# A change to a kernel

A Trainium2 kernel in Tile. Each change is traced through the code before it is run; then its result is given, and at the end why.

## The inputs

From the reference program:

~~~python
D_MODEL = 1024
BATCH = 1
SEQ = 256
DEPTH = 2
DEC_BATCH = 8
DEC_SEQ = 16
PAST_LEN = 128
CHUNK = 64
Q_BLOCK = 128
N_EVEN = (DEPTH + 1) // 2
N_ODD = DEPTH // 2
EPS = 1e-5
ROPE_THETA = 10000.0
N_MOD = 9
D_FF = ((8 * D_MODEL // 3 + 127) // 128) * 128
A_HEAD_DIM = 64
A_HEADS = D_MODEL // (4 * A_HEAD_DIM)
A_V_DIM = 2 * A_HEAD_DIM
A_SCALE = A_HEAD_DIM ** -0.5
MLA_HEADS = D_MODEL // 256
MLA_NOPE = 128
MLA_ROPE = 64
MLA_V = 128
MLA_Q_RANK = 3 * D_MODEL // 8
MLA_KV_RANK = D_MODEL // 4
MLA_SCALE = (MLA_NOPE + MLA_ROPE) ** -0.5
AB_IN = 2 * A_HEADS * 2 * A_HEAD_DIM + A_HEADS * A_V_DIM + MLA_Q_RANK + MLA_KV_RANK + MLA_ROPE
AB_OUT = A_HEADS * A_V_DIM + MLA_HEADS * MLA_V
C_HEAD_DIM = 64
C_HEADS = D_MODEL // C_HEAD_DIM
C_SCALE = C_HEAD_DIM ** -0.5
C_PAST_CHUNKS = 8
C_BAND_PAST = C_PAST_CHUNKS * CHUNK
C_BAND = C_BAND_PAST + CHUNK
REL_CLIP = 128
kernel_name = 'hybrid_streaming_encoder_step'
~~~

The reference program's inputs, by name, type and shape:

~~~text
x_prompt: float32 [1, 256, 1024]
x_sample: float32 [8, 16, 1024]
cache_a_k: float32 [1, 8, 128, 4, 2, 64]
cache_a_v: float32 [1, 8, 128, 4, 128]
cache_mla_latent: float32 [1, 8, 128, 256]
cache_mla_krope: float32 [1, 8, 128, 64]
cache_c_k: float32 [1, 8, 128, 16, 64]
cache_c_v: float32 [1, 8, 128, 16, 64]
c_prompt: float32 [1, 1024]
c_sample: float32 [8, 1024]
ada_w: float32 [2, 1024, 9216]
ada_b: float32 [2, 9216]
norm_g: float32 [2, 3, 1024]
ffn_w_in: float32 [2, 2, 1024, 5632]
ffn_w_out: float32 [2, 2, 2816, 1024]
ab_w_in: float32 [1, 1024, 2240]
a_lambda: float32 [1, 4, 64]
a_subln_g: float32 [1, 128]
mla_q_norm_g: float32 [1, 384]
mla_w_uq: float32 [1, 384, 768]
mla_kv_norm_g: float32 [1, 256]
mla_w_ukv: float32 [1, 256, 1024]
ab_w_out: float32 [1, 1024, 1024]
c_w_in: float32 [1, 1024, 3072]
c_rel_bias: float32 [1, 16, 257]
c_w_out: float32 [1, 1024, 1024]
final_norm_g: float32 [1024]
~~~

## The kernel

This version passes the check below. Parts that the changes do not touch are left out, as marked.

~~~python
import math
from contextlib import ExitStack
import concourse.bass as bass
import concourse.tile as tile
from concourse import mybir
from concourse._compat import with_exitstack
F32 = mybir.dt.float32
F32R = mybir.dt.float32r
BF16 = mybir.dt.bfloat16
AF = mybir.ActivationFunctionType
ALU = mybir.AluOpType
AX = mybir.AxisListType
PSUM = bass.MemoryType.PSUM
DRAM = bass.MemoryType.DRAM
D = 1024
KD = 8
NP = 256
NS = 8
LS = 16
NT = 384
# ... lines 21 to 23 left out
LK = PAST + LS
# ... lines 25 to 30 left out
WA, NPA, NSA = 4, 2, 3
WC, NPC, NSC = 4, 2, 3
class Weave:
    def __init__(self, width, ahead=1):
        self.width, self.ahead = width, ahead
        self.queue, self.live, self.done = [], [], set()
        self.turn = 0
        self.left = 0
    def add(self, make, stages, tag=None, need=(), load=None):
        self.queue.append([make, stages, tag, need, load])
        self.left += stages
    def fill(self):
        i = 0
        while len(self.live) < self.width and i < len(self.queue):
            make, stages, tag, need, load = self.queue[i]
            if all(n in self.done for n in need):
                self.queue.pop(i)
                arg = load() if load else None
                self.live.append([make(arg) if load else make(), tag])
# ... lines 50 to 55 left out
    def step(self, n=1):
        for _ in range(n):
# ... lines 58 to 63 left out
            try:
                next(gen)
                self.turn += 1
            except StopIteration:
                self.left += 1
                self.live.pop(self.turn)
                if tag:
                    self.done.add(tag)
    def pace(self, slots):
        self.step(-(-self.left // max(slots, 1)))
    def over(self, slots):
        count = iter(range(slots, 0, -1))
        return lambda: self.pace(next(count, 1))
    def until(self, *tags):
        for tag in tags:
            while tag not in self.done:
# ... lines 80 to 86 left out
def kernel_body(
    ctx: ExitStack, tc: tile.TileContext,
    x_prompt, x_sample, cache_a_k, cache_a_v, cache_mla_latent, cache_mla_krope,
    cache_c_k, cache_c_v, c_prompt, c_sample, ada_w, ada_b, norm_g, ffn_w_in, ffn_w_out,
# ... lines 91 to 94 left out
):
    nc = tc.nc
    pe, act, dve, pool, sp = nc.tensor, nc.scalar, nc.vector, nc.gpsimd, nc.sync
# ... lines 98 to 109 left out
    cst = ctx.enter_context(tc.tile_pool(name="cst", bufs=1))
    hpool = ctx.enter_context(tc.tile_pool(name="hpool", bufs=1))
    rawp = ctx.enter_context(tc.tile_pool(name="rawp", bufs=4))
    unitp = ctx.enter_context(tc.tile_pool(name="unitp", bufs=3))
    adap = ctx.enter_context(tc.tile_pool(name="adap", bufs=4))
    tmp = ctx.enter_context(tc.tile_pool(name="tmp", bufs=2))
    small = ctx.enter_context(tc.tile_pool(name="small", bufs=6))
    psum = ctx.enter_context(tc.tile_pool(name="psum", bufs=8, space=PSUM))
    N_UNITS, N_ADA, N_EXTRA = 3, 4, 4
    PR, SA = slice(0, NP), slice(NP, NT)
    BANKS = {"d": 4, "b": 3, "ada": 1}
    def bank(tag="b"):
        return psum.tile([128, 512], F32, tag=tag, name="bank", bufs=BANKS[tag])
    def seqs(ap):
        return ap.rearrange("p (s j) -> p s j", j=LS)
    ident = cst.tile([128, 128], F32, name="ident")
    act.dma_start(out=ident, in_=ident_in)
    ones = cst.tile([128, 128], F32, name="ones")
    dve.memset(ones, 1.0)
    epst = cst.tile([128, 1], F32, name="epst")
    dve.memset(epst, EPS)
    scT = cst.tile([128, KD, 32], F32, name="scT")
    dve.memset(scT, 0.0)
    adabT = cst.tile([128, 2, 72], F32, name="adabT")
    ngT = cst.tile([128, 56], F32, name="ngT")
    xT = [cst.tile([128, NT], F32, name=f"xT{d}") for d in range(KD)]
    modT = [cst.tile([128, 72, 9], F32, name=f"modT{l}") for l in range(2)]
    class Stream:
# ... lines 138 to 144 stand in the diff
        def dma(self):
            view = self.units[self.nd]
            t = rawp.tile(list(view.shape), F32, tag="raw", name="raw")
            sp.dma_start(out=t, in_=view)
            self.tiles.append(t)
            self.nd += 1
        def split(self):
            src = self.tiles.pop(0)
            h = unitp.tile(src.shape, F32R, tag="wh", name="wh")
            lo = unitp.tile(src.shape, F32R, tag="wl", name="wl")
            act.copy(out=h, in_=src)
            dve.tensor_tensor(out=lo, in0=src, in1=h.bitcast(F32), op=ALU.subtract)
            self.parts[self.ns] = (h, lo)
            self.ns += 1
            while len(self.tiles) < self.depth and self.nd < len(self.units):
                self.dma()
        def ahead(self, held=0):
            while self.ns < min(self.nu - held + N_UNITS, len(self.units)):
                self.split()
        def next(self, held=0):
            self.ahead(held)
            u = self.parts.pop(self.nu)
            self.nu += 1
            return u
    stream = Stream()
    def krows(w):
        return w.rearrange("(k p) f -> p k f", p=128)
    def add_cols(w, c0):
        for k0 in (0, 4):
            stream.add(krows(w)[:, k0:k0 + 4, c0:c0 + 256])
    EARLY = 3
    K_ROWS = ((0, 4), (4, 4), (8, 4), (12, 4), (16, 3), (19, 3))
# ... lines 177 to 185 stand in the diff
        for p in range(3):
            for k0, nk in K_ROWS:
                stream.add(w[:, k0:k0 + nk, p * 256:(p + 1) * 256])
        for d in (6, 7):
            for k0, nk in ((0, 8), (8, 8), (16, 6)):
                stream.add(w[:, k0:k0 + nk, d * 128:(d + 1) * 128])
        if final:
            for k0, nk in K_ROWS:
                stream.add(w[:, k0:k0 + nk, 768:1024])
    def add_tok(w, c0, n):
        for k0 in range(0, KD, 2):
            stream.add(krows(w)[:, k0:k0 + 2, c0:c0 + n])
    def add_out(w, parts):
        for ks in parts:
            for c0 in (0, 512):
                for k0 in ks:
                    stream.add(krows(w)[:, k0:k0 + 2, c0:c0 + 512])
    AB_PARTS = ((4,), (6,), (0, 2))
    C_PARTS = ((0, 2), (4, 6))
    add_ffn(0, 0, EARLY)
    for c0, n in ((1920, 320), (1536, 384), (0, 512), (512, 512), (1024, 512)):
        add_tok(ab_w_in[0], c0, n)
# ... lines 208 to 210 left out
    for t in range(4):
        for part in range(3):
            add_cols(c_w_in[0], part * D + t * 256)
# ... lines 214 to 216 left out
        (wh, wl), (xh, xl) = w, x
# ... lines 218 to 221 left out
    ADA_STEPS, ADA_BATCH = KD + 3, 4
    class Ada:
        def __init__(self):
            self.loads = [(l, m, k) for l, m in ADA for k in range(KD)]
            self.n = 0
            self.tiles = []
# ... lines 228 to 230 left out
        def load(self, pl=None, tag=None):
            l, m, k = self.loads[self.n]
            t = (pl or adap).tile([128, D], F32, tag=tag or "ada", name="ada")
            sp.dma_start(out=t, in_=ada_w[l][k * 128:(k + 1) * 128, m * D:(m + 1) * D])
            self.tiles.append((t, pl))
            self.n += 1
        def ahead(self):
            while self.n < len(self.loads):
                pl = self.extra if self.n // KD <= self.last and self.n % 2 else None
                if sum(p is pl for _, p in self.tiles) >= (N_EXTRA if pl else self.cap):
                    return
                self.load(pl)
        def run(self):
            for l, m in ADA:
                ps, due = None, []
                for k in range(KD):
                    due.append(k)
                    if len(due) >= min(ADA_BATCH, len(self.tiles)) or k == KD - 1:
                        ps = ps or bank("ada")
                        for kk in due:
                            t, _ = self.tiles.pop(0)
                            for g in range(4):
                                pe.matmul(out=ps[32 * g:32 * g + 32, 0:256], lhsT=scT[:, kk, :], rhs=t[:, g * 256:(g + 1) * 256],
                                          start=(kk == 0), stop=(kk == KD - 1), tile_position=(0, 32 * g))
                            self.ahead()
                        due = []
                    yield
                mrow = tmp.tile([128, 256], F32, tag="mrow", name="mrow", bufs=1)
                act.copy(out=mrow, in_=ps[:, 0:256])
                yield
                pt = ps[:, 256:512]
                for b in range(2):
                    pe.transpose(out=pt[:, b * 128:(b + 1) * 128], in_=mrow[:, b * 128:(b + 1) * 128], identity=ident)
                yield
                bias = adabT[:, l, m * 8:m * 8 + 8]
                for b in range(2):
                    dve.tensor_tensor(out=modT[l][:, m * 8:m * 8 + 8, :].rearrange("p (g b) s -> p b g s", b=2)[:, b],
                                      in0=pt[:, b * 128:(b + 1) * 128].rearrange("p (g s) -> p g s", s=32)[:, :, 0:9],
                                      in1=bias.rearrange("p (g b) -> p b g", b=2)[:, b].unsqueeze(2).to_broadcast([128, 4, 9]), op=ALU.add)
                self.finish(l, m, 0, KD)
                yield
        def finish(self, l, m, d, n):
            rows = modT[l][:, m * 8 + d:m * 8 + d + n, :]
            if m in (1, 4, 7):
                c = (l * 3 + m // 3) * 8 + d
                dve.tensor_scalar(out=rows, in0=rows, scalar1=1.0, scalar2=None, op0=ALU.add)
# ... lines 277 to 313 stand in the diff
                    return
                next(self.it)
                self.pos += 1
        def upto(self, l, m):
            self.limit = ADA_STEPS * (ADA.index((l, m)) + 1)
        def until(self, l, m):
            end = ADA_STEPS * (ADA.index((l, m)) + 1)
            self.limit = max(self.limit, end)
            self.step(end - self.pos)
    ada = Ada()
    def rstd_of(ss, n, dim):
        std = small.tile([128, n], F32, tag="std", name="std")
        act.activation(out=std, in_=ss, func=AF.Sqrt, scale=1.0 / dim, bias=epst)
        rs = small.tile([128, n], F32, tag="rstd", name="rstd")
        dve.reciprocal(out=rs, in_=std)
        return rs
    def warm(x):
        act.activation(out=small.tile([128, 1], F32, tag="warm", name="warm"), in_=x[:, NT - 1:NT], func=AF.Sqrt, scale=0.0, bias=epst)
    hT = [[None] * KD, [None] * KD]
    def new_h(d):
        for i in range(2):
            hT[i][d] = hpool.tile([128, NT], F32R, tag=f"h{i}{d}", name=f"h{i}{d}")
    class Norm:
        def __init__(self, l, j):
            self.mod = modT[l] if l is not None else None
# ... lines 339 to 341 left out
            self.xs = {}
        def full(self, d):
            sq = tmp.tile([128, NT], F32, tag="sq", name="sq", bufs=3)
            act.activation(out=sq, in_=xT[d], func=AF.Square)
            if self.acc is None:
                self.acc = tmp.tile([128, NT], F32, tag="acc", name="acc", bufs=1)
# ... lines 348 to 350 left out
            self.scale_s(d)
        def tail(self, d):
            sq = tmp.tile([128, NT], F32, tag="sq", name="sq", bufs=3)
            for tok in (PR, SA):
                act.activation(out=sq[:, tok], in_=xT[d][:, tok], func=AF.Square)
            self.late.append(sq)
            self.scale_s(d)
        def scale_s(self, d):
            if self.mod is not None:
                g1 = self.mod[:, (self.m0 + 1) * 8 + d, 1:9].unsqueeze(2).to_broadcast([128, NS, LS])
                self.xs[d] = tmp.tile([128, 128], F32, tag=f"xs{d}", name="xs", bufs=1)
                dve.tensor_tensor(out=seqs(self.xs[d]), in0=seqs(xT[d][:, SA]), in1=g1, op=ALU.mult)
        def sums(self, blocks):
            ps = bank()
            parts = [self.acc] + self.late
            for i, b in enumerate(blocks):
                for k, sq in enumerate(parts):
                    pe.matmul(out=ps[:, i:i + 1], lhsT=sq[:, b * 128:(b + 1) * 128], rhs=ones[:, 0:1], start=(k == 0), stop=(k == len(parts) - 1))
            return rstd_of(ps[:, 0:len(blocks)], len(blocks), D)
        def spread(self, rs):
            dg = tmp.tile([128, 3, 128], F32, tag="dg", name="dg", bufs=1)
            for b in range(3):
                if b == 2:
                    act.activation(out=dg[:, b, :], in_=ident, func=AF.Copy, scale=rs[:, b:b + 1])
                else:
                    dve.tensor_scalar(out=dg[:, b, :], in0=ident, scalar1=rs[:, b:b + 1], scalar2=None, op0=ALU.mult)
            self.bc = bank()
            pe.matmul(out=self.bc[:, 0:NT], lhsT=ones, rhs=dg.rearrange("p b c -> p (b c)"), start=True, stop=True)
            self.bs = tmp.tile([128, 128], F32, tag="bs", name="bs", bufs=1)
            act.copy(out=self.bs, in_=self.bc[:, SA])
        def h(self, ds=range(KD)):
            for d in ds:
                new_h(d)
                self.h_prompt(d, self.bc)
                self.h_sample(d, self.bs)
        def h_prompt(self, d, bc):
            g1 = self.mod[:, (self.m0 + 1) * 8 + d, 0:1]
            sh = self.mod[:, self.m0 * 8 + d, 0:1]
            u = tmp.tile([128, NP], F32, tag="up", name="up", bufs=2)
            dve.scalar_tensor_tensor(out=u, in0=bc[:, 0:NP], scalar=g1, in1=xT[d][:, PR], op0=ALU.mult, op1=ALU.mult)
            h, lo = hT[0][d][:, PR], hT[1][d][:, PR]
            act.activation(out=h, in_=u, func=AF.Identity, bias=sh, scale=1.0)
            dve.scalar_tensor_tensor(out=lo, in0=u, scalar=sh, in1=h.bitcast(F32), op0=ALU.add, op1=ALU.subtract)
        def h_sample(self, d, bs):
            sh = self.mod[:, self.m0 * 8 + d, 1:9].unsqueeze(2).to_broadcast([128, NS, LS])
            u = tmp.tile([128, 128], F32, tag="us", name="us", bufs=4)
            pool.tensor_tensor(out=u, in0=self.xs[d], in1=bs, op=ALU.mult)
            dve.tensor_tensor(out=seqs(u), in0=seqs(u), in1=sh, op=ALU.add)
            h, lo = hT[0][d][:, SA], hT[1][d][:, SA]
            act.copy(out=h, in_=u)
            pool.tensor_tensor(out=lo, in0=u, in1=h.bitcast(F32), op=ALU.subtract)
        def fill(self):
            pass
    def gate_p(l, mod, d, y):
        x = xT[d][:, PR]
        dve.scalar_tensor_tensor(out=x, in0=y[:, PR], scalar=modT[l][:, mod * 8 + d, 0:1], in1=x, op0=ALU.mult, op1=ALU.add)
    def gate_s(l, mod, d, y):
        x = xT[d][:, SA]
        g = modT[l][:, mod * 8 + d, 1:9].unsqueeze(2).to_broadcast([128, NS, LS])
        t = tmp.tile([128, 128], F32, tag="gt", name="gt")
        dve.tensor_tensor(out=seqs(t), in0=seqs(y[:, SA]), in1=g, op=ALU.mult)
        dve.tensor_tensor(out=x, in0=t, in1=x, op=ALU.add)
    def close(l, mod, ds, ys, norm):
        for d, y in zip(ds, ys):
            gate_p(l, mod, d, y)
            gate_s(l, mod, d, y)
            norm.tail(d)
        norm.spread(norm.sums(range(3)))
        norm.h()
        ada.upto(*norm.filled)
        ada.step(ADA_STEPS)
    def feature_part(banks, k0, slot=None):
        w = stream.next()
        n = w[0].shape[1]
        for kk in range(n):
            k = k0 + kk
            for mi in range(2):
                ms, out = slice(mi * 128, (mi + 1) * 128), banks[mi][:, 0:NT]
                pe.matmul(out=out, lhsT=w[0][:, kk, ms], rhs=hT[0][k], start=(k == 0), stop=False)
                pe.matmul(out=out, lhsT=w[1][:, kk, ms], rhs=hT[0][k], start=False, stop=False)
            if slot and (n == 2 or kk % 2):
                slot()
        for kk in range(n):
            k = k0 + kk
            for mi in range(2):
                pe.matmul(out=banks[mi][:, 0:NT], lhsT=w[0][:, kk, mi * 128:(mi + 1) * 128], rhs=hT[1][k], start=False, stop=(k == KD - 1))
    def feature_group(slot=None):
        banks = [bank("d"), bank("d")]
        for k0 in (0, 4):
            feature_part(banks, k0, slot)
        return banks
    def ffn(l, i, gate_mod, nxt, closing=None, early=(), side=iter(())):
        with ExitStack() as es:
            fp = es.enter_context(tc.tile_pool(name="ffn", bufs=1))
            ft = es.enter_context(tc.tile_pool(name="fft", bufs=2))
            if closing is None:
                ada.extra, ada.last = es.enter_context(tc.tile_pool(name="ffx", bufs=N_EXTRA)), ADA.index(nxt.filled)
            ah = [fp.tile([128, NT], F32R, name=f"ah{k}") for k in range(KF)]
            al = [fp.tile([128, NT], F32R, name=f"al{k}") for k in range(KF)]
            early = list(early)
            for p in range(11):
                if p >= 2:
                    next(side, None)
                g = early.pop(0) if early else feature_group()
                s = []
                for mi in range(2):
                    s.append(ft.tile([128, NT], F32, tag="s", name="s"))
                    act.activation(out=s[mi], in_=g[mi][:, 0:NT], func=AF.Silu)
                ada.step()
                u = early.pop(0) if early else feature_group()
                for mi in range(2):
                    k = 2 * p + mi
                    a = ft.tile([128, NT], F32, tag="a", name="a")
                    dve.tensor_tensor(out=a, in0=s[mi], in1=u[mi][:, 0:NT], op=ALU.mult)
                    act.copy(out=ah[k], in_=a)
                    dve.tensor_tensor(out=al[k], in0=a, in1=ah[k].bitcast(F32), op=ALU.subtract)
# ... lines 467 to 469 left out
            for p in range(3):
                y = [bank("d"), bank("d")]
                k0 = 0
                while k0 < KF:
                    w = stream.next()
                    n = w[0].shape[1]
                    for mi in range(2):
                        for kk in range(n):
                            k = k0 + kk
                            prod3(y[mi][:, 0:NT], [t[:, kk, mi * 128:(mi + 1) * 128] for t in w], (ah[k], al[k]), k == 0, k == KF - 1)
                    k0 += n
# ... lines 481 to 490 left out
            for d in (6, 7):
                y = bank("d")
                k0 = 0
                for _ in range(3):
                    w = stream.next()
                    n = w[0].shape[1]
                    for kk in range(n):
                        k = k0 + kk
                        prod3(y[:, 0:NT], [t[:, kk, :] for t in w], (ah[k], al[k]), k == 0, k == KF - 1)
                    k0 += n
# ... lines 501 to 503 left out
                if d == 6:
# ... lines 505 to 508 left out
                    warm(xT[6])
            close(l, gate_mod, [7], [y], nxt)
            ada.extra = None
    def out_product(y, c, ks, units):
        n = len(ks)
        for i in range(n):
            for j in range(2):
                k, w = ks[i] + j, units[i]
                prod3(y[:, 0:NT], [t[:, j, c:c + 128] for t in w], (hT[0][k], hT[1][k]), i == 0 and j == 0, j == 1 and i == n - 1)
    def out_half(l, ks, d0, mod, slot, done=None, left=None):
        units = [stream.next(i) for i in range(len(ks))]
        for d in range(d0, d0 + 4, 2):
            y = [bank("d"), bank("d")]
            for mi in range(2):
                out_product(y[mi], (d - d0 + mi) * 128, ks, units)
                slot()
# ... lines 525 to 527 left out
            for mi in range(2):
                gate_p(l, mod, d + mi, y[mi])
                gate_s(l, mod, d + mi, y[mi])
                if done:
                    done(d + mi)
    def out_part(l, ks, mod, slot):
        for d0 in (0, 4):
            out_half(l, ks, d0, mod, slot)
    def last_out(l, ks, mod, nxt):
# ... lines 537 to 539 left out
        warm(xT[3])
# ... lines 541 to 543 left out
    def split_h(d, src):
        new_h(d)
        act.copy(out=hT[0][d], in_=src)
        dve.tensor_tensor(out=hT[1][d], in0=src, in1=hT[0][d].bitcast(F32), op=ALU.subtract)
    def token_chunk(n, weave, slots):
        ps = [bank("d") for _ in range(3)]
        for ui in range(4):
            w = stream.next()
            for kk in range(2):
                k = 2 * ui + kk
                for b in range(3):
                    bs = slice(b * 128, (b + 1) * 128)
# ... lines 556 to 560 left out
    def token_cols(slot):
        ps = [bank("d") for _ in range(3)]
        for half in range(2):
            w = stream.next()
            for kk in range(4):
                k = 4 * half + kk
                for b in range(3):
                    bs = slice(b * 128, (b + 1) * 128)
# ... lines 569 to 573 left out
        sp.dma_start(out=prompt[b * 128:(b + 1) * 128, :] if b < 2 else sample, in_=src)
# ... lines 575 to 579 left out
    def soft_rows(S, regions, scale, P, n_rows=128):
# ... lines 581 to 595 left out
    def pt_prompt(P, pl):
        ps = bank()
        transposes(ps, [(P[:, i * 128:(i + 1) * 128], 128) for i in range(3)])
        pt = pl.tile([128, NT], F32, tag="pt", name="pt")
        act.copy(out=pt, in_=ps[:, 0:NT])
        return pt
    def pv_prompt(out, pt, v):
        ps = bank()
# ... lines 604 to 607 left out
    def ab_mixer(nxt):
        with ExitStack() as es:
            one = es.enter_context(tc.tile_pool(name="ab1", bufs=1))
            two = es.enter_context(tc.tile_pool(name="ab2", bufs=2))
# ... lines 612 to 732 left out
            def b_prompt(h):
# ... lines 734 to 739 left out
                P = two.tile([128, NT], F32, tag="P0", name="P")
# ... lines 741 to 743 left out
                pt = pt_prompt(P, two)
# ... lines 745 to 759 left out
                cl = adap.tile([128, 2, 320], F32, tag="ada", name="cl")
# ... lines 761 to 763 left out
            def b_sample(s2):
# ... lines 765 to 769 left out
                for i in range(2):
# ... lines 771 to 774 left out
                    c0 = NP + (2 * s2 + i) * LS
# ... lines 776 to 787 left out
                P = two.tile([128, LK], F32, tag="P0", name="Ps")
# ... lines 789 to 795 left out
                pt = two.tile([128, 2, 128], F32, tag="pt", name="pts")
# ... lines 797 to 843 left out
            def a_prompt(h):
# ... lines 845 to 853 left out
                P = twoa.tile([128, 2, NT], F32, tag="P2", name="P2", bufs=NPA)
# ... lines 855 to 862 left out
                pt = pt_prompt(P[:, 0, :], two)
# ... lines 864 to 872 left out
            def a_sample(s2, hf, kv):
                aqb, akT, av = at["aqb"], at["akT"], at["av"]
                c0 = NP + 2 * s2 * LS
# ... lines 876 to 886 left out
                P = twoa.tile([128, LK], F32, tag="Ps", name="Ps", bufs=NSA)
# ... lines 888 to 896 left out
                pt = twoa.tile([128, 2, 128], F32, tag="pts", name="pts", bufs=NSA)
# ... lines 898 to 914 left out
            def a_norm(hf):
# ... lines 916 to 924 left out
                for h in range(2):
# ... lines 926 to 932 left out
                    bc = bank()
                    pe.matmul(out=bc[:, 0:NT], lhsT=ones, rhs=dg.rearrange("p b c -> p (b c)"), start=True, stop=True)
                    o = twoa.tile([128, NT], F32, tag="on", name="on")
# ... lines 936 to 983 left out
            for ci, (gen, name) in enumerate(((aq_gen, "aq"), (ak_gen, "ak"))):
                ps = token_chunk(512, weave, 24 - 8 * ci)
                if ci == 0:
                    weave.until(*bqn_t, *bqr_t, "ql")
                    at["aqT"] = one.tile([128, 4, NP], F32, tag="cqT", name="aqT")
                    at["aqb"] = one.tile([128, 4, NS, 32], F32, tag="wukT", name="aqb")
# ... lines 990 to 1005 left out
            for b in range(3):
                (act.copy if b != 1 else dve.tensor_copy)(out=av[:, b, :], in_=ps[b])
                rows_out(av[:, b, :], a_v_p, a_v_s, b)
            weave.add(b_up, 4, "bu", [f"bs{i}" for i in range(4)])
# ... lines 1010 to 1013 left out
            twoa = es.enter_context(tc.tile_pool(name="aba2", bufs=2))
# ... lines 1015 to 1028 left out
            slot = weave.over(16)
            for ks in AB_PARTS[:2]:
                out_part(0, ks, 5, slot)
# ... lines 1032 to 1035 left out
    def toeplitz():
        e = tmp.tile([128, 384], F32, tag="sq", name="e", bufs=3)[0:16]
        sp.dma_start(out=e[:, 127:384], in_=c_rel_bias[0])
        dve.tensor_copy(out=e[:, 0:127], in_=e[:, 127:128].to_broadcast([16, 127]))
        yield
        rows = toep.rearrange("(q h j) -> h q j", q=128, h=16)
        for q in range(0, 128, 32):
            sp.dma_start(out=rows[:, q:q + 32, :], in_=e.unsqueeze(1).to_broadcast([16, 32, 384]))
# ... lines 1044 to 1047 left out
    def c_mixer(nxt):
        with ExitStack() as es:
            one = es.enter_context(tc.tile_pool(name="c1", bufs=1))
            two = es.enter_context(tc.tile_pool(name="c2", bufs=2))
            weave = Weave(WC)
            oraw = one.tile([128, KD, NT], F32, name="oraw")
            cqb = one.tile([128, KD, NS, 32], F32, name="cqb")
            pn = one.tile([128, 4, 128], F32, name="pn")
            bs = one.tile([128, 4, LK], F32, name="bs")
            for i in range(2):
                for h in range(4):
                    r = 64 * i + 16 * h
                    sp.dma_start(out=bs[r:r + 16, :, :], in_=toep_ap(127 + h * 384, [[16 * 384 - 1, 16], [4 * 384, 4], [1, LK]]))
            def tok_out(src, dst_p, dst_s, b, cols):
                sp.dma_start(out=dst_p[b * 128:(b + 1) * 128, cols] if b < 2 else dst_s[:, PAST - LS:PAST, cols], in_=src)
            def k_gen(ckT, b, tok):
                ps = bank()
                transposes(ps, [(tok[:, i * 128:(i + 1) * 128], 128) for i in range(2)])
                act.copy(out=ckT[:, :, b * 128:(b + 1) * 128], in_=ps[:, 0:256].rearrange("p (h q) -> p h q", h=2))
                yield
            def p_load(pr):
                bt = two.tile([128, 2, 256], F32, tag="bt", name="bt", bufs=NPC)
                sp.dma_start(out=bt, in_=toep_ap(127 + 2 * pr * 384, [[16 * 384 - 1, 128], [384, 2], [1, 256]]))
                pool.memset(bt[0:64, :, 192:256], NEG)
                return bt
            def c_prompt(qT, ckT, cv, pr, bt):
# ... lines 1074 to 1080 left out
                for hp in range(2):
# ... lines 1082 to 1084 left out
                    P = two.tile([128, NT], F32, tag="P", name="P", bufs=2 * NPC)
                    ri = soft_rows(s, QB, 1.0, P)
                    scale_rows(P, ri)
                    Ps.append(P)
                yield
                pts = []
                for hp in range(2):
                    ps = bank()
                    transposes(ps, [(Ps[hp][:, i * 128:(i + 1) * 128], 128) for i in range(3)])
                    pt = two.tile([128, NT], F32, tag="pt", name="pt", bufs=2 * NPC)
                    act.copy(out=pt, in_=ps[:, 0:NT])
                    pts.append(pt)
                yield
                ps = bank()
                for a, blk, c0, st, sp_ in ((0, 0, 0, True, True), (128, 0, 128, True, False), (128, 1, 256, False, True)):
                    for hp in range(2):
                        r = slice(64 * hp, 64 * hp + 64)
                        c = (2 * lp + hp) * 64
                        pe.matmul(out=ps[r, a:a + 128], lhsT=cv[:, blk, c:c + 64], rhs=pts[hp][:, c0:c0 + 128], start=st, stop=sp_, tile_position=(0, 64 * hp))
                dve.tensor_copy(out=oraw[:, pr, PR], in_=ps[:, 0:256])
                yield
            def s_load(s2, t):
                cols = slice(t * 256, (t + 1) * 256)
                kv = two.tile([128, 2, 2, 256], F32, tag="kv", name="kv", bufs=3)
                for j, src in enumerate((cck, ccv)):
                    sp.dma_start(out=kv[:, j], in_=src[2 * s2:2 * s2 + 2, :, cols].rearrange("s l c -> l s c"))
                return kv
            def c_sample(ckT, cv, s2, t, kv):
                cols = slice(t * 256, (t + 1) * 256)
                c0 = NP + 2 * s2 * LS
                kt = two.tile([128, 2, 2, LK], F32, tag="kts", name="kts", bufs=NSC)
                pool.tensor_copy(out=kt[:, :, :, 128:LK], in_=ckT[:, :, c0:c0 + 2 * LS].rearrange("p r (i j) -> p i r j", i=2))
                ps = bank()
                transposes(ps, [(kv[:, 0, i, r * 128:(r + 1) * 128], 128) for i in range(2) for r in range(2)])
                act.copy(out=kt[:, :, :, 0:128], in_=ps.rearrange("p (i r q) -> p i r q", i=2, r=2))
                yield
                S = bank()
                for i in range(2):
                    for r in range(2):
                        a = 64 * i + 32 * r
                        pe.matmul(out=S[a:a + 32, 0:LK], lhsT=cqb[:, 2 * t + r, 2 * s2 + i, :], rhs=kt[:, i, r, :], start=True, stop=True, tile_position=(0, a))
                dve.tensor_tensor(out=S[:, 0:LK], in0=S[:, 0:LK], in1=bs[:, t, :], op=ALU.add)
                P = two.tile([128, LK], F32, tag="Ps", name="Ps", bufs=NSC)
                ri = soft_rows(S, ((0, LK),), 1.0, P)
                for i in range(2):
                    c = (2 * s2 + i) * LS
                    act.copy(out=pn[64 * i:64 * i + 64, s2, c:c + LS], in_=P[64 * i:64 * i + 64, 128:LK])
# ... lines 1132 to 1134 left out
                pt = two.tile([128, 2, 128], F32, tag="pts", name="pts", bufs=NSC)
                act.copy(out=pt, in_=ps[:, 0:256].rearrange("p (a q) -> p a q", a=2))
                yield
                ps = bank()
                for j in range(2):
                    for i in range(2):
                        for r in range(2):
                            a = 64 * i + 32 * r
                            v = cv[:, 2, r * 128:(r + 1) * 128] if j else kv[:, 1, i, r * 128:(r + 1) * 128]
                            pe.matmul(out=ps[a:a + 32, 0:128], lhsT=pt[:, j, a:a + 32], rhs=v, start=(j == 0), stop=(j == 1), tile_position=(0, a))
                o = two.tile([128, 128], F32, tag="o", name="o", bufs=NSC)
                dve.tensor_scalar(out=o, in0=ps[:, 0:128], scalar1=ri, scalar2=None, op0=ALU.mult)
                for j, dst in enumerate((c_k_s, c_v_s)):
                    sp.dma_start(out=dst[2 * s2:2 * s2 + 2, 0:PAST - LS, cols].rearrange("s l c -> l s c"), in_=kv[LS:PAST, j])
# ... lines 1149 to 1152 left out
                for hp in range(2):
                    r = slice(64 * hp, 64 * hp + 64)
                    (act.copy if hp else dve.tensor_copy)(out=oraw[r, 2 * t:2 * t + 2, c0:c0 + 2 * LS].rearrange("p r (i j) -> p r i j", i=2), in_=v[r, :, :, hp, :])
                yield
            for t in range(4):
# ... lines 1158 to 1160 left out
                slot = weave.over(12)
                ps = feature_group(slot)
# ... lines 1163 to 1165 left out
                qT = two.tile([128, 2, NP], F32, tag="qT", name="qT")
                for mi in range(2):
                    act.activation(out=qT[:, mi, :], in_=ps[mi][:, PR], func=AF.Copy, scale=C_SCALE)
                    for hp in range(2):
                        r = slice(64 * hp, 64 * hp + 64)
                        dve.tensor_scalar(out=cqb[r, 2 * t + mi, :, 16 * hp:16 * hp + 16], in0=seqs(ps[mi][r, SA]), scalar1=C_SCALE, scalar2=None, op0=ALU.mult)
                ada.step()
                ps = token_cols(slot)
                ckT = two.tile([128, 2, NT], F32, tag="ckT", name="ckT")
                for b in range(3):
                    tok = two.tile([128, 256], F32, tag="tok", name="tok", bufs=4)
                    (act.copy if b != 1 else dve.tensor_copy)(out=tok, in_=ps[b][:, 0:256])
# ... lines 1178 to 1181 left out
                ps = token_cols(slot)
                weave.until(*[f"k{t}{b}" for b in range(3)])
                cv = two.tile([128, 3, 256], F32, tag="cv", name="cv")
                for b in range(3):
                    (act.copy if b != 1 else dve.tensor_copy)(out=cv[:, b, :], in_=ps[b][:, 0:256])
# ... lines 1187 to 1195 left out
                split_h(h, oraw[:, h, :])
            ada.until(1, 5)
            out_part(1, C_PARTS[0], 5, weave.over(8))
            weave.drain(lambda: ada.step())
            for h in range(4, 8):
                split_h(h, oraw[:, h, :])
            last_out(1, C_PARTS[1], 5, nxt)
    norms = {}
    for l in range(2):
        for j in range(3):
            norms[l, j] = Norm(l, j)
            norms[l, j].first, norms[l, j].wants, norms[l, j].filled = (l, 3 * j + 1), (l, 3 * j), (l, 3 * j + 2)
    with tc.tile_pool(name="start", bufs=1) as st:
        crow = st.tile([9, D], F32, name="crow")
        sp.dma_start(out=crow[0:1, :], in_=c_prompt)
        sp.dma_start(out=crow[1:9, :], in_=c_sample)
        arow = st.tile([72, 2, 128], F32, name="arow")
        act.dma_start(out=arow, in_=ada_b.rearrange("l (t p) -> t l p", p=128))
        grow = st.tile([56, 128], F32, name="grow")
        act.dma_start(out=grow[0:48, :], in_=norm_g.rearrange("l j (t p) -> (l j t) p", p=128))
        act.dma_start(out=grow[48:56, :], in_=final_norm_g.rearrange("(t p) -> t p", p=128))
# ... lines 1217 to 1233 stand in the diff
            for k in range(KD):
                pe.transpose(out=ps[:, 32 * k:32 * k + 9], in_=srow[:, k * 128:(k + 1) * 128], identity=ident[0:9, 0:9])
            dve.tensor_copy(out=scT[:, :, 0:9], in_=ps[:, 0:256].rearrange("p (k s) -> p k s", s=32)[:, :, 0:9])
            ss0 = small.tile([128, 3], F32, tag="ssl", name="ssl")
# ... lines 1238 to 1249 stand in the diff
            for l in range(2):
                pe.transpose(out=ps[:, 72 * l:72 * l + 72], in_=arow[:, l, :], identity=ident[0:72, 0:72])
# ... lines 1252 to 1304 stand in the diff
    ada.upto(0, 6)
    ada.cap = 2
    ab_mixer(norms[0, 2])
    ada.cap = N_ADA
    ada.upto(1, 0)
    ffn(0, 1, 8, norms[1, 0], side=toeplitz())
    ada.upto(1, 3)
    ffn(1, 0, 2, norms[1, 1])
    ada.upto(1, 6)
    c_mixer(norms[1, 2])
    fin = ctx.enter_context(tc.tile_pool(name="fin", bufs=1))
    ytok = fin.tile([128, 3, D], F32, name="ytok")
    def gained(d, i):
        tok, n = (PR, SA)[i], (2, 1)[i]
        xg = fin.tile([128, n * 128], F32, tag=f"xg{i}", name="xg", bufs=2)
        (dve if d == KD - 1 else pool).tensor_scalar(out=xg, in0=xT[d][:, tok], scalar1=ngT[:, 48 + d:49 + d], scalar2=None, op0=ALU.mult)
        return xg
    def rows(d, i, xg):
        n = (2, 1)[i]
        ps = bank()
        for b in range(n):
            pe.transpose(out=ps[:, b * 128:(b + 1) * 128], in_=xg[:, b * 128:(b + 1) * 128], identity=ident)
        act.copy(out=ytok[:, 2 * i:2 * i + n, d * 128:(d + 1) * 128], in_=ps[:, 0:n * 128].rearrange("p (b f) -> p b f", b=n))
    class Final(Norm):
# ... lines 1329 to 1336 left out
        def fill(self):
            for _ in range(2):
                if self.todo:
                    rows(*self.todo.pop(0))
    final = Final(None, 0)
    def finish(ah, al):
        w2 = slice(768, 1024)
        room = [adap.tile([128, D], F32, tag="ada", name="room") for _ in range(2)]
        gtok, gate, gx = room[0][:, 0:256], room[0][:, 256:512].rearrange("p (a f) -> p a f", a=2), room[0][:, 512:1024].rearrange("p (a f) -> p a f", a=2)
        sp.dma_start(out=gtok, in_=final_norm_g[w2].unsqueeze(0).to_broadcast([128, 256]))
        for j in range(2):
            dve.tensor_copy(out=seqs(gate[:, j, :]), in_=modT[1][:, 8 * 8 + 6 + j, 1:9].unsqueeze(2).to_broadcast([128, NS, LS]))
        warm(xT[5])
        for d in (6, 7):
            y = bank("d")
            k0 = 0
            while k0 < KF:
                w = stream.next()
                n = w[0].shape[1]
                for kk in range(n):
                    k = k0 + kk
                    prod3(y[:, PR], [t[:, kk, :] for t in w], (ah[k][:, PR], al[k][:, PR]), k == 0, k == KF - 1)
                k0 += n
                final.fill()
            gate_p(1, 8, d, y)
            sq = tmp.tile([128, NT], F32, tag="sq", name="sq", bufs=3)
            act.activation(out=sq[:, PR], in_=xT[d][:, PR], func=AF.Square)
            final.late.append(sq)
            final.todo.append((d, 0, gained(d, 0)))
            if d == 6:
                ps = bank()
                transposes(ps, [(gate[:, 0, :], 128), (gate[:, 1, :], 128), (xT[6][:, SA], 128), (xT[7][:, SA], 128)])
                act.copy(out=gx, in_=ps.rearrange("p (a f) -> p a f", a=2))
                ps = bank()
                pe.matmul(out=ps[:, 0:1], lhsT=final.acc[:, SA], rhs=ones[:, 0:1], start=True, stop=True)
                part = fin.tile([128, 1], F32, name="part")
                dve.tensor_scalar(out=part, in0=ps[:, 0:1], scalar1=1.0 / D, scalar2=EPS, op0=ALU.mult, op1=ALU.add)
# ... lines 1374 to 1376 left out
        for b in range(2):
            dve.tensor_scalar(out=ytok[:, b, :], in0=ytok[:, b, :], scalar1=rs[:, b:b + 1], scalar2=None, op0=ALU.mult)
            sp.dma_start(out=y_p[b * 128:(b + 1) * 128, :], in_=ytok[:, b, :])
        y = bank("d")
        k0 = 0
        while k0 < KF:
            w = stream.next()
            n = w[0].shape[1]
            for kk in range(n):
                k = k0 + kk
                prod3(y[:, 0:256], (ah[k][:, SA], al[k][:, SA]), [t[:, kk, :] for t in w], k == 0, k == KF - 1)
            k0 += n
        t, junk = room[1][:, 0:256], room[1][:, 256:512]
        ss = fin.tile([128, 1], F32, name="ss")
        dve.tensor_tensor(out=t, in0=y[:, 0:256], in1=gx[:, 0, :], op=ALU.mult)
        dve.tensor_tensor(out=t, in0=t, in1=gx[:, 1, :], op=ALU.add)
        act.activation(out=junk, in_=t, func=AF.Square, accum_out=ss)
        dve.tensor_tensor(out=ytok[:, 2, w2], in0=t, in1=gtok, op=ALU.mult)
        std = small.tile([128, 1], F32, tag="std", name="std")
        act.activation(out=std, in_=ss, func=AF.Sqrt, scale=1.0 / D, bias=part)
        rs = small.tile([128, 1], F32, tag="rstd", name="rstd")
        dve.reciprocal(out=rs, in_=std)
        act.activation(out=ytok[:, 2, 0:384], in_=ytok[:, 2, 0:384], func=AF.Copy, scale=rs)
        dve.tensor_scalar(out=ytok[:, 2, 384:1024], in0=ytok[:, 2, 384:1024], scalar1=rs, scalar2=None, op0=ALU.mult)
        sp.dma_start(out=y_s, in_=ytok[:, 2, :])
    ffn(1, 1, 8, final, finish)
_INS = ['x_prompt', 'x_sample', 'cache_a_k', 'cache_a_v', 'cache_mla_latent', 'cache_mla_krope',
        'cache_c_k', 'cache_c_v', 'c_prompt', 'c_sample', 'ada_w', 'ada_b', 'norm_g', 'ffn_w_in', 'ffn_w_out',
# ... lines 1405 to 1410 left out
def _constants():
    import numpy as np
    ident = np.eye(128, dtype=np.float32)
    pos = np.concatenate([np.arange(NP), np.tile(np.arange(PAST, PAST + LS), NS)]).astype(np.float32)
# ... lines 1415 to 1424 left out
def kernel(**inputs):
# ... lines 1426 to 1433 left out
    for name in _INS + list(consts):
        a = _np.ascontiguousarray(inputs[name] if name in inputs else consts[name])
        arrays[f"in_{name}_dram"] = a
        args.append(nc.dram_tensor(f"in_{name}_dram", a.shape, _mybir.dt.from_np(a.dtype), kind="ExternalInput").ap())
    for i, shape in enumerate(_OUTS):
        args.append(nc.dram_tensor(f"out_{i}_dram", shape, F32, kind="ExternalOutput").ap())
# ... lines 1440 to 1443 left out
~~~

## The check

Each version is built for the chip and then run in the instruction-level simulator with its race detector on. The run must end, and the outputs must be finite and agree with the reference within bounds. A version can fail by a data race, a semaphore race, a deadlock, NaN or inf, wrong values, a read of memory that it has not written, or a refusal by the build. The simulator fills memory that was never written with NaN and refuses most reads of bytes that still belong to an earlier tile. Tile gives a tile its slot at its first write; tiles of one tag take their slots in the order in which the code first writes them, while other ready work may be reordered; a deadlock over slots is found when the kernel is built. The race detector takes semaphore waits and drains, with what follows from them, as order. Queue order serves between TensorE's matmuls and transposes, except in the row-tile case below; on another engine it does not order a compute instruction's write after an earlier compute instruction's read, whatever the distance. It also counts as data races, when nothing orders them, two engines on one PSUM bank and 32-partition quadrant, reads included; two matmuls from different row tiles of one tiling mode into one bank and quadrant; and two Pool instructions in which different Q7 cores both read or both write the same 16 partitions, the cores being counted from each operand's start partition. A wait on an engine's compute instruction covers its earlier compute instructions. Most reads of SBUF or PSUM bytes last written under another tensor's name are refused, padding included.

## Change 1, to the kernel above

~~~diff
--- before.py
+++ after.py
@@ -138,7 +138,7 @@
         def __init__(self):
             self.units = []
             self.nd = self.ns = self.nu = 0
-            self.depth = 2
+            self.depth = 4
             self.tiles, self.parts = [], {}
         def add(self, view):
             self.units.append(view)
@@ -177,9 +177,11 @@
     def add_ffn(l, i, early=0, final=False):
         groups = [half * DFF + p * 256 for p in range(11) for half in range(2)]
         w = krows(ffn_w_in[l, i])
-        for k0 in range(0, KD, 2) if early else ():
+        n = 2 if (l, i) == (0, 0) else 4
+        for k0 in (0, 4):
             for c0 in groups[:early]:
-                stream.add(w[:, k0:k0 + 2, c0:c0 + 256])
+                for k in range(k0, k0 + 4, n):
+                    stream.add(w[:, k:k + n, c0:c0 + 256])
         for c0 in groups[early:]:
             add_cols(ffn_w_in[l, i], c0)
         w = krows(ffn_w_out[l, i])
@@ -277,37 +279,29 @@
                 dve.tensor_tensor(out=rows, in0=rows, in1=ngT[:, c:c + n].unsqueeze(2).to_broadcast([128, n, 9]), op=ALU.mult)
             if m in (2, 8):
                 dve.tensor_scalar(out=rows, in0=rows, scalar1=0.5, scalar2=None, op0=ALU.mult)
-        def quarter_load(self, pl, q):
+        def half_load(self, pl, m, half):
             tiles = []
-            for k in range(0, KD, 4):
-                for m in (1, 0):
-                    t = pl.tile([128, 4, 256], F32, tag="quarter", name="quarter", bufs=12)
-                    c0 = m * D + q * 256
-                    sp.dma_start(out=t, in_=ada_w[0][k * 128:(k + 4) * 128, c0:c0 + 256].rearrange("(k p) f -> p k f", p=128))
-                    tiles.append(t)
+            for k in range(0, KD, 2):
+                t = pl.tile([128, 2, 512], F32, tag="half", name="half", bufs=12)
+                sp.dma_start(out=t, in_=ada_w[0][k * 128:(k + 2) * 128, m * D + half * 512:m * D + half * 512 + 512].rearrange("(k p) f -> p k f", p=128))
+                tiles.append(t)
             return tiles
-        def quarter(self, tiles):
+        def half(self, m, half, tiles):
             ps = bank("ada")
-            for i in range(2):
-                for j in range(2):
-                    for k in range(4):
-                        for g in range(2):
-                            pe.matmul(out=ps[64 * j + 32 * g:64 * j + 32 * g + 32, 0:128], lhsT=scT[:, 4 * i + k, :],
-                                      rhs=tiles[2 * i + j][:, k, g * 128:(g + 1) * 128],
-                                      start=(i == 0 and k == 0), stop=(i == 1 and k == 3), tile_position=(0, 64 * j + 32 * g))
+            for k in range(KD):
+                for g in range(4):
+                    pe.matmul(out=ps[32 * g:32 * g + 32, 0:128], lhsT=scT[:, k, :], rhs=tiles[k // 2][:, k % 2, g * 128:(g + 1) * 128],
+                              start=(k == 0), stop=(k == KD - 1), tile_position=(0, 32 * g))
             mrow = tmp.tile([128, 256], F32, tag="mrow", name="mrow", bufs=1)
             act.copy(out=mrow[:, 0:128], in_=ps[:, 0:128])
             return ps, mrow
-        def quarter_mod(self, q, ps, mrow):
+        def half_mod(self, m, half, ps, mrow):
             pt = ps[:, 256:384]
             pe.transpose(out=pt, in_=mrow[:, 0:128], identity=ident)
-            for j, m in enumerate((1, 0)):
-                c = m * 8 + 2 * q
-                rows = modT[0][:, c:c + 2, :]
-                dve.tensor_tensor(out=rows, in0=pt[:, 64 * j:64 * j + 64].rearrange("p (g s) -> p g s", s=32)[:, :, 0:9],
-                                  in1=adabT[:, 0, c:c + 2].unsqueeze(2).to_broadcast([128, 2, 9]), op=ALU.add)
-                if m == 1:
-                    dve.tensor_tensor(out=rows, in0=rows, in1=ngT[:, 2 * q:2 * q + 2].unsqueeze(2).to_broadcast([128, 2, 9]), op=ALU.mult)
+            c = m * 8 + half * 4
+            dve.tensor_tensor(out=modT[0][:, c:c + 4, :], in0=pt.rearrange("p (g s) -> p g s", s=32)[:, :, 0:9],
+                              in1=adabT[:, 0, c:c + 4].unsqueeze(2).to_broadcast([128, 4, 9]), op=ALU.add)
+            self.finish(0, m, half * 4, 4)
         def step(self, n=1):
             for _ in range(n):
                 if self.pos >= self.limit:
@@ -1217,17 +1211,17 @@
         xtok = st.tile([128, 3, D], F32, name="xtok")
         for b in range(3):
             sp.dma_start(out=xtok[:, b, :], in_=xp_in[b * 128:(b + 1) * 128, :] if b < 2 else xs_in)
-        loads = [ada.quarter_load(st, 0)]
-        for _ in range(EARLY):
+        scale0, shift0 = ada.half_load(st, 1, 0), ada.half_load(st, 0, 0)
+        for _ in range(4):
             stream.dma()
-        loads.append(ada.quarter_load(st, 1))
+        scale1 = ada.half_load(st, 1, 1)
         norm = norms[0, 0]
         with tc.manual_schedule(engines={mybir.EngineType.PE, mybir.EngineType.Activation, mybir.EngineType.DVE, mybir.EngineType.Pool}):
             idle = bank("d")
             def keep(n):
                 for _ in range(n):
                     pe.matmul(out=idle[:, 0:128], lhsT=ones, rhs=ones, start=True, stop=True)
-            keep(11)
+            keep(10)
             srow = st.tile([9, D], F32, name="srow")
             act.activation(out=srow, in_=crow, func=AF.Silu)
             ps = bank()
@@ -1238,12 +1232,12 @@
             for b in range(3):
                 junk = st.tile([128, D], F32, name="junk")
                 act.activation(out=junk, in_=xtok[:, b, :], func=AF.Square, accum_out=ss0[:, b:b + 1])
-            keep(8)
+            keep(6)
             for d in range(KD):
                 ps = bank()
                 for b in range(3):
                     pe.transpose(out=ps[:, b * 128:(b + 1) * 128], in_=xtok[:, b, d * 128:(d + 1) * 128], identity=ident)
-                (act.copy if d % 3 == 2 else dve.tensor_copy)(out=xT[d], in_=ps[:, 0:NT])
+                (act.copy if d > 3 and d % 2 else dve.tensor_copy)(out=xT[d], in_=ps[:, 0:NT])
                 if d == 3:
                     rs = rstd_of(ss0, 3, D)
             ps = bank()
@@ -1252,53 +1246,54 @@
             pe.transpose(out=ps[:, 144:200], in_=grow, identity=ident[0:56, 0:56])
             dve.tensor_copy(out=adabT.rearrange("p l t -> p (l t)"), in_=ps[:, 0:144])
             dve.tensor_copy(out=ngT, in_=ps[:, 144:200])
-            dve.tensor_scalar(out=adabT[:, 0, 8:16], in0=adabT[:, 0, 8:16], scalar1=1.0, scalar2=None, op0=ALU.add)
+            keep(2)
             norm.spread(rs)
-            xn = [st.tile([128, NT], F32, name=f"xn{d}") for d in range(KD)]
-            def normal(d):
-                dve.tensor_tensor(out=xn[d], in0=xT[d], in1=norm.bc[:, 0:NT], op=ALU.mult)
-            def modulated(d):
+            ups = [st.tile([128, NP], F32, name=f"up{d}") for d in range(KD)]
+            uss = [st.tile([128, 128], F32, name=f"us{d}") for d in range(KD)]
+            def scaled(d):
+                norm.scale_s(d)
+                pool.tensor_tensor(out=uss[d], in0=norm.xs[d], in1=norm.bs, op=ALU.mult)
+                dve.scalar_tensor_tensor(out=ups[d], in0=norm.bc[:, 0:NP], scalar=modT[0][:, 8 + d, 0:1], in1=xT[d][:, PR], op0=ALU.mult, op1=ALU.mult)
+            def shifted(d):
                 new_h(d)
-                g1, sh = modT[0][:, 8 + d, 0:1], modT[0][:, d, 0:1]
-                us = tmp.tile([128, 128], F32, tag="us", name="us", bufs=4)
-                for i, (m, op) in enumerate(((8, ALU.mult), (0, ALU.add))):
-                    dve.tensor_tensor(out=seqs(us), in0=seqs(us if i else xn[d][:, SA]), in1=modT[0][:, m + d, 1:9].unsqueeze(2).to_broadcast([128, NS, LS]), op=op)
-                act.activation(out=hT[0][d][:, PR], in_=xn[d][:, PR], func=AF.Identity, bias=sh, scale=g1)
+                sh, us = modT[0][:, d, 0:1], uss[d]
+                dve.tensor_tensor(out=seqs(us), in0=seqs(us), in1=modT[0][:, d, 1:9].unsqueeze(2).to_broadcast([128, NS, LS]), op=ALU.add)
+                act.activation(out=hT[0][d][:, PR], in_=ups[d], func=AF.Identity, bias=sh, scale=1.0)
                 act.copy(out=hT[0][d][:, SA], in_=us)
+                dve.scalar_tensor_tensor(out=hT[1][d][:, PR], in0=ups[d], scalar=sh, in1=hT[0][d][:, PR].bitcast(F32), op0=ALU.add, op1=ALU.subtract)
                 pool.tensor_tensor(out=hT[1][d][:, SA], in0=us, in1=hT[0][d][:, SA].bitcast(F32), op=ALU.subtract)
-                u = tmp.tile([128, NP], F32, tag="up", name="up", bufs=2)
-                dve.tensor_scalar(out=u, in0=xn[d][:, PR], scalar1=g1, scalar2=sh, op0=ALU.mult, op1=ALU.add)
-                dve.tensor_tensor(out=hT[1][d][:, PR], in0=u, in1=hT[0][d][:, PR].bitcast(F32), op=ALU.subtract)
+            def modulation(m, half, tiles, n):
+                made = ada.half(m, half, tiles)
+                keep(n)
+                ada.half_mod(m, half, *made)
+            modulation(1, 0, scale0, 2)
             for d in range(4):
-                normal(d)
-            keep(6)
-            made = ada.quarter(loads[0])
-            keep(1)
-            ada.quarter_mod(0, *made)
+                scaled(d)
+            keep(10)
+            modulation(0, 0, shift0, 2)
             stream.split()
-            keep(7)
-            modulated(0)
+            keep(5)
+            shifted(0)
+            shifted(1)
             early = [[bank("d"), bank("d")], [bank("d"), bank("d")], [bank(), bank()]]
-            for q in range(4):
-                feature_part(early[0], 2 * q, lambda done=[]: q == 0 and not done and (done.append(1), modulated(1)))
-                if q == 0:
-                    for d in range(4, KD):
-                        normal(d)
-                if q < 2:
-                    loads.append(ada.quarter_load(st, q + 2))
-                feature_part(early[1], 2 * q)
-                if q < 3:
-                    made = ada.quarter(loads[q + 1])
-                    count = iter(range(2))
-                    def slot():
-                        if next(count) == 0:
-                            ada.quarter_mod(q + 1, *made)
-                            modulated(2 * q + 2)
-                            modulated(2 * q + 3)
-                    feature_part(early[2], 2 * q, slot)
-                else:
-                    feature_part(early[2], 2 * q)
-        stream.depth = 4
+            feature_part(early[0], 0)
+            shifted(2)
+            shifted(3)
+            feature_part(early[0], 2)
+            shift1 = ada.half_load(st, 0, 1)
+            for k0 in (0, 2):
+                feature_part(early[1], k0)
+            modulation(1, 1, scale1, 0)
+            for d in range(4, KD):
+                scaled(d)
+            for k0 in (0, 2):
+                feature_part(early[2], k0)
+            modulation(0, 1, shift1, 0)
+            for d in range(4, KD):
+                shifted(d)
+            for banks in early:
+                for k0 in (4, 6):
+                    feature_part(banks, k0)
         ada.ahead()
     ada.upto(0, 3)
     ffn(0, 0, 2, norms[0, 1], early=early)
~~~

### Trace

1. Hunks in order.
 - `Stream.__init__`: `depth` 2 to 4; touches tag "raw".
 - `add_ffn`: order of the early weight units.
 - `Ada`: `quarter_*` replaced by `half_load`, `half`, `half_mod`; tag "half" with 12 buffers, the "ada" PSUM bank, `mrow`, `modT[0]`.
 - Start loads: two `half_load`s, four `stream.dma()`, a third `half_load`.
 - `keep` counts 11 to 10 and 8 to 6; `xT` copies on ScalarE for d = 5, 7.
 - `adabT[:, 0, 8:16]` no longer gets +1; a new `keep(2)`.
 - `xn` replaced by `ups`, `uss`; `scaled`, `shifted`, `modulation`; new order of `feature_part`; the late `stream.depth = 4` removed.

2. Raw slots. `rawp` has `bufs=4`; four `stream.dma()` fill units 0..3. The first `split` pops unit 0, reads it by `act.copy` and `dve.tensor_tensor`, then `while len(self.tiles) < self.depth` issues unit 4, since 3 < 4. Unit 4 takes unit 0's slot after both reads, which come earlier in the code. Each later split issues one more likewise. A fifth live raw tile would need a DMA ahead of its split, and none is issued there.

3. Unit order. With (0, 0), n = 2, so the queue is, for k0 = 0: g0 k0, g0 k2, g1 k0, g1 k2, g2 k0, g2 k2; then for k0 = 4: g0 k4, g0 k6, and so on: 12 units. Consumption is `early[0]` with 0, 2; `early[1]` with 0, 2; `early[2]` with 0, 2; then `for banks in early: for k0 in (4, 6)`. Twelve calls match twelve units. `start=(k == 0)` is true only in each bank's first part and `stop` at k = 7 in its last. Other `add_ffn` calls are in lines left out; with the default early = 0, `groups[:0]` adds nothing.

4. Weight-slot cycle? `unitp` holds 3. The explicit `split` makes unit 0. The first `next` runs `ahead` up to ns = 3, making units 1, 2. The second makes unit 3 in unit 0's slot, whose matmuls were issued one call earlier and need only `shifted(0)` and `shifted(1)`. A middle trip: `early[2]` at 0 (nu = 4) makes unit 6 in the slot of unit 3, read by `early[1]` at 2. After `modulation(0, 1)` and `shifted(4..7)`, `early[0]` at 4 (nu = 6) makes unit 8 in unit 5's slot, read by `early[2]` at 2. Every wait points backwards in the engines' fixed order, so no cycle forms.

5. PSUM "d": 4 slots, but `idle` plus four early banks is five tiles. `early[0]` takes two of the free three, `early[1]` one more, and its second must take `idle`'s. Is any `keep` issued after that? `keep(5)` precedes `early[0]`; the later calls are `modulation(1, 1, scale1, 0)` and `modulation(0, 1, shift1, 0)`, where `range(0)` issues nothing. So `idle` is over in time.

6. PSUM "b": 3 slots. `norm.bc` must now live until `scaled(7)`. Between `spread` and there no other `bank()` is written; `early[2]` takes the other two at its first matmuls. Three tiles, three slots. ScalarE reads `bc[:, SA]` into `bs` and VectorE then reads `bc[:, 0:NP]` in the same bank: Tile orders a same-bank pair of two engines within a tensor.

7. The "ada" bank. `half` writes `ps[32 * g:..., 0:128]` for g = 0..3, so all 128 partitions are written before `act.copy(out=mrow[:, 0:128]...)`. Each column tile has its own quadrant and its own k = 0 start, and as the Trainium skill's PSUM page has it, the clearing reaches only the bank on the quadrants written; the four groups do not disturb each other. The transpose into `ps[:, 256:384]` depends on `mrow`, therefore follows the ScalarE read. The next `half` waits for VectorE's read of `pt` through the single slot, and that read is earlier in the code.

8. Modulation values. Row 32g + s, column p holds feature (4·half + g)·128 + p of sample s. After the transpose, `pt[p, 32g + s]` viewed as "(g s)" and cut to 0:9 is [128, 4, 9], matching `modT[0][:, c:c + 4, :]` with c = 8m + 4·half and `adabT[:, 0, c:c + 4]`. Does the lost +1 matter? `self.finish(0, m, half * 4, 4)` adds 1.0 for m = 1 and multiplies by `ngT[:, c:c + n]` with c = d = 4·half. For m = 0 neither branch runs. That replaces both removed lines exactly.

9. Half loads. Tile i holds k = 2i, 2i + 1; the matmul uses `tiles[k // 2][:, k % 2, ...]` with `scT[:, k, :]`: consistent at k = 0, 3, 7. Slots: 12 tiles from scale0, shift0, scale1. `shift1` reuses scale0's four, read by `modulation(1, 0)`, long before. In the code it comes behind raw DMAs that wait for splits 0..3, none of which needs `shift1`.

10. Written before read? `scaled(d)` for d < 4 reads modT rows 8 + d after `modulation(1, 0)`; `shifted(0..3)` reads rows 0..3 after `modulation(0, 0)`; d = 4..7 follow `modulation(1, 1)` and `modulation(0, 1)`. `uss[d]` is written whole by Pool from `xs[d]` and `bs`, then updated by VectorE; `ups[d]` is written whole by VectorE. `feature_part(early[0], 0)` needs h0, h1, and at 2 needs h2, h3, made by then. Both halves PR and SA of `hT[0]` and `hT[1]` are written in `shifted`.

11. Legality. Pool's inputs `xs`, `bs`, `uss` are SBUF, and all operands start at partition 0, so each Q7 core stays on its own partitions. VectorE's `scalar_tensor_tensor` has one PSUM input, `bc`; `xT` and the scalar are SBUF. The `hT[1]` write has the form of `h_prompt`.

12. Space. `xn` was 8·1536 = 12288 B; `ups` and `uss` are 8·1024 + 8·512 = 12288 B. A quarter tile was 4·256·4 = 4096 B, a half tile 2·512·4 = 4096 B, both 12 deep. Even by live tags in tmp, up and us (2048 + 2048) give way to xs (8·512). No growth.

13. Values: u = bc·g1·x, then u + shift, is the normalisation `Norm.h_prompt` and `h_sample` perform. Line 339 to 341, which set `m0`, are left out; `h_prompt` uses the same `m0` for shift and `m0 + 1` for scale, fitting m = 0 and 1.

14. Weighing: no fault found. The riskiest access is the write of `early[1]`'s second bank into `idle`'s slot, closed by the zero counts in the two late `modulation` calls; next is the long life of `bc`, closed by three "b" slots. A pass is expected.

Verdict before the run: it passes the check (chance of passing: 90 in 100).

### Result

The version passed the check. It also gave the right result on a Trainium2 chip.

## Why change 1 passed

A near version deadlocked:

~~~text
DeadlockException: Deadlock detected!
Tile bank_397 (needed by I-472, InstMatmult from kernel.py::423) is waiting for a slot of tag 'd' of pool 'psum' (bufs=4); all of that tag's slots are held by bank_151, bank_394, bank_395, bank_396.
Tile wh_482 (needed by I-484, InstTensorCopy from kernel.py::155) is waiting for a slot of tag 'wh' (without tag= or offset=, a tile's tag is its name) of pool 'unitp' (bufs=3); all of that tag's slots are held by wh_406, wh_438, wh_464.
[cut]
~~~

From that version to this one:

~~~diff
--- before.py
+++ after.py
@@ -1289,6 +1289,5 @@
             for k0 in (0, 2):
                 feature_part(early[2], k0)
-            modulation(0, 1, shift1, 2)
-            keep(6)
+            modulation(0, 1, shift1, 0)
             for d in range(4, KD):
                 shifted(d)
~~~

The tightest place is PSUM tag "d": `BANKS` gives it 4 slots, while `idle` and the four tiles of `early[0]` and `early[1]` make five. `early[1]`'s second bank therefore needs the slot of `idle`, which comes free only after the last matmul of a `keep`. In this version `modulation(0, 1, shift1, 0)` runs `keep(0)`, as `modulation(1, 1, scale1, 0)` does, so the last real use of `idle` is `keep(5)`, before `early[0]`.

The near version had `modulation(0, 1, shift1, 2)` and `keep(6)` after the feature parts of `early[1]` and `early[2]`. `idle` then stayed live, and its later matmuls stood in the fixed TensorE order behind the very matmul that needed its slot. The message shows this: `bank_397` waits for tag 'd', all held by `bank_151` (likely `idle`) and `bank_394` to `bank_396` (likely `early[0]` and `early[1]`'s first). The waiting `wh_482` likely follows: a weight slot is held by the unit whose matmul is stuck.

The rule is from the code and the message: a slot is freed only after its tile's last use, so that use must not be ordered behind the taker's first write.

The trace in hindsight. The forecast was right. Step 5 decided it: five tiles on four "d" slots, closed by the zero counts in the two late `modulation` calls, exactly what the near run breaks. Recounted and true: the twelve early units and their slot reuse (steps 3, 4), the twelve "half" slots (9) and the 12288 B (12). Step 13 rested on the left-out lines that set `m0`; the result settles that doubt. It also settles the weight-slot order of step 4 and the life of `bc` in step 6.

To carry over. When filler matmuls into a scratch PSUM tile are added or moved under a fixed engine order, count the live tiles of its tag against the slots and check that the scratch tile's last use comes before the first write of the tile that must take its slot.
